# A change to a kernel

A Trainium2 kernel in Tile. Each change is traced through the code before it is run; then its result is given, and at the end why.

## The inputs

From the reference program:

~~~python
D_MODEL = 1024
BATCH = 1
SEQ = 512
DEPTH = 2
N_MIXERS = 4
EPS = 1e-6
Q_BLOCK = 128
D_FF = 4 * D_MODEL
DSA_HEADS = 8
DSA_HEAD_DIM = D_MODEL // DSA_HEADS
IDX_HEADS = 8
IDX_DIM = 64
TOPK_MAX = 256
DSA_IN = 3 * D_MODEL + IDX_HEADS * IDX_DIM + IDX_DIM + IDX_HEADS
CONV_WIDTH = 31
MLA_HEADS = 16
MLA_Q_LORA = 384
MLA_KV_LORA = 256
MLA_NOPE = 64
MLA_ROPE = 32
MLA_V = 64
ROPE_THETA = 10000.0
MLA_IN = MLA_Q_LORA + MLA_KV_LORA + MLA_ROPE
GDN_HEADS = 8
GDN_DK = 128
GDN_DV = 128
GDN_CONV = 4
GDN_CHUNK = 64
GDN_HK = GDN_HEADS * GDN_DK
GDN_HV = GDN_HEADS * GDN_DV
GDN_IN = 2 * GDN_HK + 2 * GDN_HV + 2 * GDN_HEADS
kernel_name = 'hybrid_dsa_conformer_mla_gdn_trunk'
_first_inputs = setup_inputs
_narrow_inputs = setup_inputs
~~~

The reference program's inputs, by name, type and shape:

~~~text
x: float32 [1, 512, 1024]
norm_mix_g: float32 [2, 1024]
norm_mlp_g: float32 [2, 1024]
final_g: float32 [1024]
mlp_w1: float32 [2, 1024, 4096]
mlp_w2: float32 [2, 4096, 1024]
dsa_w_in: float32 [1, 1024, 3656]
dsa_idx_k_g: float32 [1, 64]
dsa_idx_k_b: float32 [1, 64]
dsa_w_out: float32 [1, 1024, 1024]
conv_w_pw1: float32 [1, 1024, 2048]
conv_b_pw1: float32 [1, 2048]
conv_w_dw: float32 [1, 31, 1024]
conv_b_dw: float32 [1, 1024]
conv_ln_g: float32 [1, 1024]
conv_ln_b: float32 [1, 1024]
conv_w_pw2: float32 [1, 1024, 1024]
conv_b_pw2: float32 [1, 1024]
mla_w_in: float32 [0, 1024, 672]
mla_q_norm_g: float32 [0, 384]
mla_w_uq: float32 [0, 384, 1536]
mla_kv_norm_g: float32 [0, 256]
mla_w_ukv: float32 [0, 256, 2048]
mla_w_out: float32 [0, 1024, 1024]
gdn_w_in: float32 [0, 1024, 4112]
gdn_conv_w: float32 [0, 4, 3072]
gdn_a_log: float32 [0, 8]
gdn_dt_bias: float32 [0, 8]
gdn_o_norm_g: float32 [0, 128]
gdn_w_out: float32 [0, 1024, 1024]
~~~

## The kernel

This version passes the check below. Parts that the changes do not touch are left out, as marked.

~~~python
from contextlib import ExitStack
from itertools import islice
import concourse.bass as bass
import concourse.tile as tile
from concourse import mybir
from concourse.masks import make_identity
from concourse._compat import with_exitstack
F32 = mybir.dt.float32
F32R = mybir.dt.float32r
AF = mybir.ActivationFunctionType
OP = mybir.AluOpType
PSUM = bass.MemoryType.PSUM
PE = mybir.EngineType.PE
ACT = mybir.EngineType.Activation
DVE = mybir.EngineType.DVE
P = 128
S = 512
D = 1024
KC = D // P
NB = S // P
DFF = 4096
H = 8
IH = 8
ID = 64
TOPK = 128
TAPS = 31
PAD = TAPS - 1
EPS = 1e-6
NEG = -3.0e38
TAKEN = -3.3e38
CUT = -3.2e38
TAPS0 = ((3, 5), (2, 7), (3, 7), (3, 6), (4, 9), (4, 7), (6, 1), (6, 2))
TAPS1 = {5: (6, 5), 6: (6, 2), 7: (6, 3)}
ASIDE = (0, 6, 7)
WHOLE = 5
ROW = 512
FILL = 64
HS = S // 2
LATE = ((4, 5, 6), (0, 2, 3, 7), (1,))
# ... lines 40 to 47 left out
):
    nc = tc.nc
    small = ctx.enter_context(tc.tile_pool(name="small", bufs=1))
    const = ctx.enter_context(tc.tile_pool(name="const", bufs=1))
    resid = ctx.enter_context(tc.tile_pool(name="resid", bufs=1))
    wraw = ctx.enter_context(tc.tile_pool(name="wraw", bufs=2))
    tmp = ctx.enter_context(tc.tile_pool(name="tmp", bufs=3))
    acc = ctx.enter_context(tc.tile_pool(name="acc", bufs=4, space=PSUM))
    def whole(n):
        return -(-4 * n // ROW) * ROW // 4
    def rows(w):
        return w.rearrange("(k p) c -> p k c", p=P)
    def load(w, k0, kn, c0, cn):
        t = wraw.tile([P, kn, cn], F32, tag="wraw", name="wraw")
        nc.sync.dma_start(t, rows(w)[:, k0:k0 + kn, c0:c0 + cn])
        return t
    wsplit = []
    def split(src, eng=None, pool=None, tag="w", bufs=None):
        a, b = src.shape[1], src.shape[2]
        hi, lo = ((pool or wsplit[-1]).tile([P, whole(a * b)], F32R, tag=tag + x, name=tag + x, bufs=bufs)
                  [:, :a * b].rearrange("p (a b) -> p a b", a=a) for x in ("hi", "lo"))
        nc.scalar.activation(hi, src, AF.Copy)
        (eng or nc.vector).tensor_sub(lo, src, hi.bitcast(F32))
        return hi, lo
    def mm3(ps, wh, wl, xh, xl, start, stop):
        nc.tensor.matmul(ps, wh, xh, start=start, stop=False)
        nc.tensor.matmul(ps, wh, xl, start=False, stop=False)
        nc.tensor.matmul(ps, wl, xh, start=False, stop=stop)
    def table(func, src):
        t = small.tile([P, 8], F32, tag="v", name="table", bufs=3)
        nc.scalar.activation(t[:, 0:1], src[:, 0:1], func)
    def bank(name="mm"):
        return acc.tile([P, S], F32, tag="mm", name=name)
    def proj(w, x2, eng=None, off=0):
        raws, pools = {}, {}
        def unit(j, kh):
            i = (j + off) // 2
            j0, j1 = max(2 * i - off, 0), min(2 * i - off + 2, KC)
            if i not in raws:
                if len(raws) > 1:
                    raws.pop(next(iter(raws)))
                raws[i] = load(w, 0, KC, j0 * P, (j1 - j0) * P)
            return split(raws[i][:, kh * 4:kh * 4 + 4, (j - j0) * P:(j - j0 + 1) * P], eng, pools.get(j),
                         bufs=4 if j in pools else None)
        def block(js, cs=slice(0, S), kept=None, pss=None, ks=range(KC), first=True, last=True):
            kept = {} if kept is None else kept
            pss = pss or [bank() for _ in js]
            for n, k in enumerate(ks):
                kh = k // 4
                for j in js:
                    if (j, kh) not in kept:
                        kept[j, kh] = unit(j, kh)
                xh, xl = x2[k]
                for j, ps in zip(js, pss):
                    hi, lo = kept[j, kh]
                    mm3(ps[:, cs], hi[:, k % 4, :], lo[:, k % 4, :], xh[:, cs], xl[:, cs],
                        first and n == 0, last and n == len(ks) - 1)
            return pss
        block.unit, block.pools = unit, pools
        return block
    ones_d = small.tile([P, FILL // 4], F32, name="ones_d")
    nc.gpsimd.memset(ones_d, 1.0 / D)
    ident = const.tile([P, P], F32, name="ident")
    make_identity(nc, ident)
    ones = const.tile([P, P], F32, name="ones")
    nc.gpsimd.memset(ones, 1.0)
    ones_p = const.tile([P, P], F32, name="ones_p")
    nc.gpsimd.memset(ones_p, 1.0 / P)
    mhalf = small.tile([P, 8], F32, name="mhalf")
    nc.gpsimd.memset(mhalf, -0.5)
    pm0 = small.tile([P, 2 * KC], F32, name="pm0")
    pv = const.tile([P, P], F32, name="pv")
    cw = const.tile([P, 2 * P], F32, name="cw")[:, :KC * TAPS].rearrange("p (c t) -> p c t", t=TAPS)
    hT_all = resid.tile([P, KC, S], F32, name="hT")
    hT = [hT_all[:, c] for c in range(KC)]
    ghi = [resid.tile([P, S], F32R, name=f"ghi{c}") for c in range(KC)]
    glo = [resid.tile([P, S], F32R, name=f"glo{c}") for c in range(KC)]
    g2 = list(zip(ghi, glo))
    vecs = {}
    def vec(name, c=0):
        if name == "mix":
            return pm0[:, c:c + 1]
        return pv[:, vecs[name] + c:vecs[name] + c + 1]
    def scaled(c, g, src=None, cs=slice(0, S)):
        src = hT[c][:, cs] if src is None else src
        nc.scalar.activation(ghi[c][:, cs], src, AF.Copy, scale=g)
        nc.vector.scalar_tensor_tensor(glo[c][:, cs], src, g, ghi[c][:, cs].bitcast(F32),
                                       op0=OP.mult, op1=OP.subtract)
    def inv_root(ps, n, scale, name):
        v = small.tile([P, 8], F32, tag="v", name="v", bufs=3)
        nc.vector.tensor_scalar(v[:, :n], ps, scale, EPS, op0=OP.mult, op1=OP.add)
        r = small.tile([P, 8], F32, tag=name, name=name, bufs=1)
        nc.gpsimd.tensor_tensor(r[:, :n], v[:, :n], mhalf[:, :n], op=OP.pow)
        return r[:, :n]
    def broadcast(cols, n, ps):
        dg = tmp.tile([P, NB, P], F32, tag="sq", name="diag")
        for b in range(n):
            nc.vector.tensor_scalar(dg[:, b, :], ident, cols[:, b:b + 1], None, op0=OP.mult)
            nc.tensor.matmul(ps[:, b * P:(b + 1) * P], ones, dg[:, b, :], start=True, stop=True)
        t = tmp.tile([P, S], F32, tag="rmsb", name="rmsb", bufs=1)
        nc.scalar.activation(t[:, :n * P], ps[:, :n * P], AF.Copy)
        return t
    def rms_start():
        return [tmp.tile([P, S], F32, tag="ss", name="ss", bufs=1), {}]
    def rms_add(st, c, cs=slice(0, S)):
        sq = tmp.tile([P, S], F32, tag="sq", name="sq")
        nc.scalar.activation(sq[:, cs], hT[c][:, cs], AF.Square)
        ss, seen = st
        if cs.start not in seen:
            seen[cs.start] = sq
        elif seen[cs.start] is not None:
            nc.gpsimd.tensor_add(ss[:, cs], seen[cs.start][:, cs], sq[:, cs])
            seen[cs.start] = None
        else:
            nc.gpsimd.tensor_add(ss[:, cs], ss[:, cs], sq[:, cs])
    def rms_cols(st, ps=None):
        ps = ps or bank("rms_ps")
        for b in range(NB):
            nc.tensor.matmul(ps[:, b:b + 1], st[0][:, b * P:(b + 1) * P], ones[:, 0:1], start=True, stop=True)
        return inv_root(ps[:, :NB], NB, 1.0 / D, "rms")
    w_in = dsa_w_in[0]
    with tc.tile_pool(name="wsplit_att", bufs=5) as ws, \
            tc.tile_pool(name="att", bufs=1) as att, \
            tc.tile_pool(name="att_ps", bufs=2, space=PSUM) as att_ps:
        wsplit.append(ws)
        def lg():
            return att_ps.tile([P, S], F32, tag="lg", name="lg")
        def misc():
            return att_ps.tile([P, S], F32, tag="misc", name="misc")
        tri = att.tile([P, P], F32, name="tri")
# ... lines 178 to 181 left out
        ki_h = att.tile([P, S], F32R, name="ki_h")
        ki_l = att.tile([P, S], F32R, name="ki_l")
        wi = small.tile([P, NB, IH], F32, name="wi")
        score = [None] + [att.tile([P, (i + 1) * P], F32, name=f"score{i}") for i in range(1, NB)]
        def ev():
            return att.tile([P, S], F32, tag="ev", name="ev", bufs=3)
        pr = {kind: proj(w_in[:, c0:c0 + D], g2, nc.gpsimd, off=1) for kind, c0 in (("k", D), ("q", 0))}
        def evac2(ps, th, tl, cs=slice(0, S), eng=nc.vector):
            f = ev()[:, cs]
            nc.vector.tensor_mul(f, ps[:, cs], rrow[0][:, cs])
            nc.scalar.activation(th, f, AF.Copy)
            eng.tensor_sub(tl, f, th.bitcast(F32))
        qi, rrow = [], []
        def q_end(j):
            qh = att.tile([P, S - P], F32R, tag="qh", name="qh", bufs=4)
            ql = att.tile([P, S - P], F32R, tag="ql", name="ql", bufs=4)
            evac2(q_ps[j], qh, ql, slice(P, S))
            qi.append((qh, ql))
        vps, v_raw = {}, {}
        def v_parts(half, kb):
            ws = {}
            for k, b in kb:
                if k not in ws:
# ... lines 205 to 210 left out
                    if k == KC - 1:
                        v_raw.clear()
                if b not in vps:
                    vps[b] = bank(f"vps{b}")
                hi, lo = ws[k]
                tb = slice(b * P, (b + 1) * P)
                mm3(vps[b], ghi[k][:, tb], glo[k][:, tb], hi[:, 0, :], lo[:, 0, :], k == 0, k == KC - 1)
                yield
        def v_all(ks):
            return [(k, b) for k in ks for b in range(NB)]
        with tc.tile_pool(name="setup", bufs=1) as setup:
            warm = small.tile([P, 8], F32, name="warm")
            nc.scalar.activation(warm, mhalf, AF.Copy)
            idle = setup.tile([P, 2 * P], F32, name="idle")
            nc.vector.memset(idle, 0.0)
            idle_ps = lg()
            for _ in range(3):
                nc.tensor.matmul(idle_ps[:, :2 * P], idle[:, :P], idle, start=True, stop=True)
            vm = setup.tile([2 * KC, P], F32, name="vm")
            nc.scalar.dma_start(vm, norm_mix_g.rearrange("l (c p) -> (l c) p", p=P))
# ... lines 231 to 233 left out
            for i in range(4):
                xs.append(setup.tile([P, NB, 2 * P], F32, name=f"xs{i}"))
                nc.sync.dma_start(xs[i], xv[:, :, i * 2 * P:(i + 1) * 2 * P])
                t = setup.tile([P, whole(2 * nx)], F32, name=f"xw{i}")
                xw.append(t[:, :2 * nx].rearrange("p (k c) -> p k c", k=2))
                nc.scalar.dma_start(xw[i], rows(w_in)[:, 2 * i:2 * i + 2, 3 * D:])
            vr = setup.tile([P, P], F32, name="vr")
            nc.gpsimd.memset(vr, 0.0)
            n = 0
            for name, a in (("ikg", dsa_idx_k_g), ("ikb", dsa_idx_k_b)):
# ... lines 244 to 253 left out
            cwr = setup.tile([TAPS, D], F32, name="cwr")
# ... lines 255 to 259 left out
            def stream(k):
                hi, lo = split(xw[k // 2][:, k % 2:k % 2 + 1, 2 * P:], nc.gpsimd, setup, "xw", 2)
                hi, lo = hi[:, 0, :], lo[:, 0, :]
                first, last = k == 0, k == KC - 1
                mm3(k_ps[:nkw], hi[:, 2 * P:], lo[:, 2 * P:], ghi[k], glo[k], first, last)
                for j in range(2):
                    js = slice(j * P, (j + 1) * P)
                    mm3(q_ps[j][:, P:], hi[:, js], lo[:, js], ghi[k][:, P:], glo[k][:, P:], first, last)
            for c in range(KC):
                ps = (lg if c == 2 else misc)()
                for b in range(NB):
                    nc.tensor.transpose(ps[:, b * P:(b + 1) * P],
# ... lines 272 to 282 left out
            ssq = small.tile([P, NB, 4], F32, name="ssq")
            for i in range(4):
                for b in range(NB):
                    sq = tmp.tile([P, S], F32, tag="sq", name="sq")
                    nc.scalar.activation(sq[:, :2 * P], xs[i][:, b, :], AF.Square, accum_out=ssq[:, b, i:i + 1])
            ss = small.tile([P, NB], F32, name="ss0")
            nc.vector.reduce_sum(ss, ssq, axis=mybir.AxisListType.X)
            rcol = inv_root(ss, NB, 1.0 / D, "rms")
            rrow.append(broadcast(rcol, NB, misc()))
            pv_ps = misc()
            nc.tensor.transpose(pv_ps[:, :P], vr, ident)
            nc.vector.tensor_copy(pv, pv_ps[:, :P])
            def q_rest(j):
                q_ps.append(lg())
                for k2 in range(0, KC, 2):
                    hi, lo = split(xw[k2 // 2][:, :, (j - 2) * P:(j - 1) * P], None, setup, "xv", 2)
                    for z in range(2):
                        k = k2 + z
                        mm3(q_ps[j][:, P:], hi[:, z, :], lo[:, z, :], ghi[k][:, P:], glo[k][:, P:],
                            k == 0, k == KC - 1)
            q_end(0)
# ... lines 304 to 307 left out
            kt = setup.tile([P, whole(NB * nkw)], F32, name="kt")[:, :NB * nkw].rearrange("p (b d) -> p b d", b=NB)
            nc.vector.tensor_mul(kt, kt_ps, rcol.unsqueeze(2).to_broadcast([P, NB, nkw]))
            mu = small.tile([P, NB], F32, name="mu")
            nc.vector.reduce_sum(mu, kt[:, :, :ID], axis=mybir.AxisListType.X)
            nc.vector.tensor_scalar(mu, mu, 1.0 / ID, None, op0=OP.mult)
            kc = setup.tile([P, NB, ID], F32, name="kc")
            nc.vector.tensor_sub(kc, kt[:, :, :ID], mu.unsqueeze(2).to_broadcast([P, NB, ID]))
            ksq = setup.tile([P, NB, ID], F32, name="ksq")
            nc.vector.tensor_mul(ksq, kc, kc)
            var = small.tile([P, NB], F32, name="var")
            nc.vector.reduce_sum(var, ksq, axis=mybir.AxisListType.X)
            kr = inv_root(var, NB, 1.0 / ID, "kr")
            kn = ev().rearrange("p (b r d) -> p b r d", b=NB, r=2)
            for r in range(2):
                nc.vector.tensor_mul(kn[:, :, r, :], kc, kr.unsqueeze(2).to_broadcast([P, NB, ID]))
            nc.vector.tensor_scalar(wi, kt[:, :, ID:], IH ** -0.5 * ID ** -0.5, None, op0=OP.mult)
            q_rest(2)
            q_rest(3)
# ... lines 326 to 336 left out
            kif = ev()
            nc.vector.tensor_scalar(kif, kn_ps, vec("ikg"), vec("ikb"), op0=OP.mult, op1=OP.add)
            nc.scalar.activation(ki_h, kif, AF.Copy)
            nc.vector.tensor_sub(ki_l, kif, ki_h.bitcast(F32))
# ... lines 341 to 343 left out
        with tc.tile_pool(name="heads", bufs=1) as heads:
            vh, vl, v3 = [], [], []
            def v_end():
# ... lines 347 to 349 left out
                for b in range(NB):
                    if b == NB - 1:
                        f = heads.tile([P, S], F32, tag="v3", name="v3")
# ... lines 353 to 357 left out
                    th = heads.tile([P, S], F32R, tag=f"vh{b}", name="vh")
                    tl = heads.tile([P, S], F32R, tag=f"vl{b}", name="vl")
# ... lines 360 to 364 left out
            def slot(kind, h, part):
                return heads.tile([P, S], F32R, tag=f"{kind}{h % 4}{part}", name=f"{kind}{part}")
            def qk_block(kind, h):
                th, tl = slot(kind, h, "h"), slot(kind, h, "l")
                evac2(pr[kind]([h])[0], th, tl, eng=nc.gpsimd)
                qk[kind, h] = th, tl
            with tc.tile_pool(name="idx", bufs=2) as idx:
                def scores(j):
                    qh, ql = qi[j]
                    for i in range(1, NB):
# ... lines 375 to 380 left out
                        for r, sp in enumerate(sps):
                            h = (2 * j + r + IH // 2) % IH
                            w = wi[:, i, h:h + 1]
                            if j + r == 0:
                                nc.vector.tensor_scalar(score[i], sp[:, :n], 0.0, w, op0=OP.max, op1=OP.mult)
                            else:
                                rl = idx.tile([P, S], F32, tag="rl", name="rl", bufs=2)
                                nc.scalar.activation(rl[:, :n], sp[:, :n], AF.Relu)
                                nc.vector.scalar_tensor_tensor(score[i], rl[:, :n], w, score[i],
                                                               op0=OP.mult, op1=OP.add)
                            yield
                def topk(rounds):
                    for _ in rounds:
                        m8s = []
                        for i in range(1, NB):
                            m8s.append(small.tile([P, 8], F32, tag=f"m8{i}", name="m8", bufs=2))
                            nc.vector.max(m8s[-1], score[i])
                        for i in range(1, NB):
                            nc.vector.match_replace(score[i], m8s[i - 1], score[i], TAKEN)
                with tc.manual_schedule(engines={PE}):
                    between = islice(v0, 13)
                    for j in range(IH // 2):
                        for _ in scores(j):
                            next(between, None)
                    for i in range(1, NB):
                        nc.vector.tensor_add(score[i][:, i * P:], score[i][:, i * P:], tri)
# ... lines 407 to 416 left out
                for i in range(1, NB):
                    nc.vector.tensor_scalar(score[i], score[i], CUT, NEG, op0=OP.is_gt, op1=OP.mult)
                bias = [tri] + score[1:]
            with tc.tile_pool(name="att_p", bufs=2) as att_p:
                probs, oT = {}, {}
                def soft(h):
                    kh, kl = qk["k", h]
                    qh, ql = qk["q", h]
                    nm = small.tile([P, NB], F32, tag="nm", name="nm", bufs=2)
                    sm = small.tile([P, NB], F32, tag="sm", name="sm", bufs=2)
                    pm = []
                    for i in range(NB):
# ... lines 429 to 431 left out
                        nw = max(n, 2 * P)
                        mm3(lp[:, :nw], qh[:, q], ql[:, q], kh[:, :nw], kl[:, :nw], True, True)
                        pt = att_p.tile([P, n], F32, tag=f"p{i}", name="p")
                        nc.vector.tensor_tensor_reduce(pt, lp[:, :n], bias[i], op0=OP.add, op1=OP.min,
                                                       scale=-(P ** -0.5), scalar=3.0e38, accum_out=nm[:, i:i + 1])
                        nc.scalar.activation(pt, pt, AF.Exp, bias=nm[:, i:i + 1], scale=-1.0,
                                             accum_out=sm[:, i:i + 1])
                        pm.append(pt)
                    rs = small.tile([P, NB], F32, tag="rs", name="rs", bufs=2)
                    nc.vector.reciprocal(rs, sm)
                    for i in range(NB):
                        nc.vector.tensor_scalar(pm[i], pm[i], rs[:, i:i + 1], None, op0=OP.mult)
                    probs[h] = pm
                def apply(h):
# ... lines 446 to 448 left out
                    for j in range(NB):
# ... lines 450 to 453 left out
                        if j < NB - 1:
                            th = att_p.tile([P, n], F32R, tag=f"pth{j}", name="pth", bufs=1)
                            tl = att_p.tile([P, n], F32R, tag=f"ptl{j}", name="ptl", bufs=1)
                            nc.scalar.activation(th, tp[:, :n], AF.Copy)
                            nc.vector.tensor_sub(tl, tp[:, :n], th.bitcast(F32))
                            mm3(op[:, j * P:], vh[j][:, hc], vl[j][:, hc], th, tl, j == 0, False)
                        else:
                            tf = att_p.tile([P, n], F32, tag="ptf", name="ptf", bufs=1)
                            nc.scalar.activation(tf, tp[:, :n], AF.Copy)
                            nc.tensor.matmul(op[:, j * P:], v3[0][:, hc], tf, start=False, stop=True)
                    if h < 4:
                        th = heads.tile([P, S], F32R, name=f"oh{h}")
                        tl = heads.tile([P, S], F32R, name=f"ol{h}")
                    else:
                        th, tl = slot("q", h, "h"), slot("q", h, "l")
                    nc.scalar.activation(th, op, AF.Copy)
# ... lines 470 to 472 left out
                def wo(j, ks):
                    for k in ks:
                        kh = k // 4
                        if kh not in wo_raw:
                            wo_raw[kh] = load(dsa_w_out[0], kh * 4, 4, 0, S)
                        if j not in wo_ps:
                            wo_ps[j] = bank()
                        if (j, kh) not in wo_units:
                            wo_units[j, kh] = split(wo_raw[kh][:, :, j * P:(j + 1) * P], nc.gpsimd)
                        hi, lo = wo_units[j, kh]
                        mm3(wo_ps[j], hi[:, k % 4, :], lo[:, k % 4, :], *oT[k], k == 0, k == KC - 1)
                soft(0)
                soft(1)
# ... lines 486 to 520 left out
                def wo_end(c, ps):
                    nc.vector.tensor_add(hT[c], ps, hT[c])
                    scaled(c, vec("mlp", c))
                    rms_add(st, c)
# ... lines 525 to 530 left out
    def strassen(pool, y, first_xs, v, u, dbank, rr):
        xs = [[t[:, 2 * i:2 * i + 2] for i in range(4)] for t in first_xs]
        xs += [[pool.tile([P, 5, HS], F32R, name=f"x{part}{i}") for i in range(4)] for part in "hl"]
        xop, vs = {}, {}
        for i in range(4):
            for z, name in enumerate(("b11", "d1")):
                xop[name, i] = xs[0][i][:, z], xs[1][i][:, z]
            for z, name in enumerate(("b21", "b22", "e2", "e3", "e4")):
                xop[name, i] = xs[2][i][:, z], xs[3][i][:, z]
        def parts(src, hi, lo):
            nc.scalar.activation(hi, src, AF.Copy)
            nc.vector.tensor_sub(lo, src, hi.bitcast(F32))
        def hidden(j, ps):
            i = j // 2
            r = tmp.tile([P, S], F32, tag="sq", name="hr")
            nc.vector.scalar_tensor_tensor(r, ps, 0.0, rr[0], op0=OP.max, op1=OP.mult)
            r = r.rearrange("p (h t) -> p h t", h=2)
            if j % 2 == 0:
                vi = vs[i] = v(i)
                nc.scalar.activation(vi[:, 0:3:2], r, AF.Square)
                nc.vector.tensor_sub(vi[:, 1], vi[:, 0], vi[:, 2])
                parts(vi[:, :2], xs[0][i], xs[1][i])
            else:
                vi, ui = vs[i], u(i)
                nc.scalar.activation(ui[:, :2], r, AF.Square)
                nc.vector.scalar_tensor_tensor(ui[:, 2], ui[:, 1], -1.0, vi[:, 1], op0=OP.mult, op1=OP.subtract)
                nc.vector.tensor_sub(ui[:, 3], ui[:, 1], vi[:, 2])
                nc.vector.scalar_tensor_tensor(ui[:, 4], ui[:, 2], -1.0, ui[:, 0], op0=OP.mult, op1=OP.subtract)
                parts(ui, xs[2][i], xs[3][i])
        def down(w, fresh=False, complete=lambda t, half: None, amid=lambda: None):
            def raw(r, k, tag=None):
                t = (pool if tag else wraw).tile([P, 4, S], F32, tag=tag or "wraw", name="wraw", bufs=2)
                nc.sync.dma_start(t, rows(w)[:, k:KC:2, r * S:(r + 1) * S])
                return t
            a = {"a11": raw(0, 0), "a21": raw(1, 0), "a22": raw(1, 1, "wd")}
            banks, seen = {}, set()
            def product(bk, wn, xn, start):
                for k in range(4):
                    if wn == "a22" and k == 2:
                        amid()
                    hi, lo = split(a[wn][:, k:k + 1, :])
                    xh, xl = xop[xn, k]
                    for z in range(2):
                        if (bk, z) not in banks:
                            banks[bk, z] = bank(bk) if bk == "al" else dbank(bk)
                        zs = slice(z * P, (z + 1) * P)
                        for n, (l, m) in enumerate(((xh, hi), (xl, hi), (xh, lo))):
                            nc.tensor.matmul(banks[bk, z], l[:, zs], m[:, 0, :], start=start and k == n == 0,
                                             stop=k == 3 and n == 2, skip_group_check=not start)
            def to(bk, t, half, sign):
                for z in range(2):
                    o = y[2 * t + z][:, half * S:(half + 1) * S]
                    if fresh and (t, half) not in seen:
                        nc.scalar.activation(o, banks[bk, z], AF.Copy, scale=float(sign))
                    else:
                        (nc.vector.tensor_add if sign > 0 else nc.vector.tensor_sub)(o, o, banks[bk, z])
                seen.add((t, half))
            product("al", "a11", "b11", True)
            to("al", 0, 0, 1)
            s = a["s"] = pool.tile([P, 4, S], F32, tag="wd", name="ws", bufs=2)
            nc.vector.tensor_add(s, a["a21"], a["a22"])
            product("ga", "s", "d1", True)
            to("ga", 1, 1, -1)
            nc.vector.tensor_add(s, s, a["a11"])
            nc.vector.tensor_add(a["a21"], a["a21"], a["a11"])
            a["a12"] = raw(0, 1)
            product("al", "s", "e2", False)
            to("al", 1, 0, 1)
            product("be", "a12", "b21", True)
            to("be", 0, 0, 1)
            complete(0, 0)
            product("al", "a21", "e3", False)
            to("al", 1, 1, -1)
            complete(1, 1)
            nc.vector.tensor_add(s, s, a["a12"])
            product("ga", "s", "b22", False)
            to("ga", 1, 0, 1)
            complete(1, 0)
            product("al", "a22", "e4", False)
            to("al", 0, 1, -1)
            complete(0, 1)
        return hidden, down
    NG = DFF // D
    aproj, gproj = (proj(conv_w_pw1[0][:, i * D:(i + 1) * D], g2, off=1) for i in range(2))
    pw1, pw1_kept = [], ({}, {})
    def pw1_first(k):
        for i, p in enumerate((aproj, gproj)):
            if k == 0:
                pw1_kept[i].update(((0, kh), p.unit(0, kh)) for kh in range(2))
            ps = p([0], kept=pw1_kept[i], pss=pw1[i:i + 1], ks=(k,), first=k == 0, last=k == KC - 1)
            if k == 0:
                pw1.extend(ps)
    wsplit.append(ctx.enter_context(tc.tile_pool(name="wsplit_mid", bufs=8)))
    conv_ctx = ExitStack()
    late = conv_ctx.enter_context(tc.tile_pool(name="late", bufs=1))
    diags = {}
    def stacked_taps():
        for i, cc in enumerate(LATE):
            ns = [max(TAPS0[c][0], TAPS1.get(c, (0, 0))[0]) for c in cc]
            t = late.tile([P, sum(ns), 4, 32], F32, tag=f"late{i}", name=f"diag{i}")
            for c, n in zip(cc, ns):
                diags[c] = t[:, :n]
                t = t[:, n:]
        t = tmp.tile([P, S], F32, tag="sq", name="cw4")
        cw4, sel = t[:, :2 * P], t[:, 2 * P:2 * P + 32]
        nc.gpsimd.tensor_add(sel, ident[:, 0:32], ident[:, 32:64])
        for z in (2, 3):
            nc.gpsimd.tensor_add(sel, sel, ident[:, z * 32:(z + 1) * 32])
        ps = bank("cw4_ps")
        for i in range(2):
            r = tmp.tile([P, S], F32, tag="sq", name="cwr")[:, :P].rearrange("p (s i) -> p s i", s=4)
            if i:
                nc.gpsimd.memset(r, 0.0)
            for a in range(4 - i):
                t = 16 * i + 4 * a
                nc.sync.dma_start(r[a * 32:(a + 1) * 32],
                                  conv_w_dw[0][t:t + 4].rearrange("s (g i) -> g s i", i=32))
            nc.tensor.transpose(ps[:, i * P:(i + 1) * P], r.rearrange("p s i -> p (s i)"), ident)
        nc.vector.tensor_copy(cw4, ps[:, :2 * P])
        for c in range(KC):
            for a in range(diags[c].shape[1]):
                k0 = a * 32 + 4 * c
                nc.gpsimd.tensor_mul(diags[c][:, a], sel.unsqueeze(1).to_broadcast([P, 4, 32]),
                                     cw4[:, k0:k0 + 4].unsqueeze(2).to_broadcast([P, 4, 32]))
    with tc.tile_pool(name="m1", bufs=1) as m1, \
            tc.tile_pool(name="m1_ps", bufs=4, space=PSUM) as m1_ps:
        def d1bank(name):
            return m1_ps.tile([P, S], F32, tag="dn", name=name)
        y1 = [m1.tile([P, D], F32, name=f"y1{b}") for b in range(NB)]
        rr = []
        hidden1, down1 = strassen(m1, y1,
                                  [late.tile([P, 8, HS], F32R, tag=f"late{z}", name=f"x{z}") for z in range(2)],
                                  lambda i: m1.tile([P, 3, HS], F32, tag="v", name="v"),
                                  lambda i: m1.tile([P, 5, HS], F32, tag="u", name="u"), d1bank, rr)
        def turned(c):
            ps = d1bank("yt")
            for b in range(NB):
                nc.tensor.transpose(ps[:, b * P:(b + 1) * P], y1[b][:, c * P:(c + 1) * P], ident)
            nc.vector.tensor_add(hT[c], ps, hT[c])
            scaled(c, vec("mix", KC + c))
            rms_add(st, c)
        def all_turned(cc):
            for c in cc:
                turned(c)
        def taps_made(t, half):
            if t == half == 0:
                stacked_taps()
        with tc.manual_schedule(engines={PE}):
            for g in range(NG):
                up, first = proj(mlp_w1[0][:, g * D:(g + 1) * D], g2), []
                if g == 0:
                    first += up([0])
                    cols = rms_cols(st)
                    first += up([1])
                    rr.append(broadcast(cols, NB, bank("bc")))
                for j in range(KC):
                    hidden1(j, first[j] if j < len(first) else up([j])[0])
                w2 = mlp_w2[0][g * D:(g + 1) * D, :]
                if g < NG - 1:
                    down1(w2, g == 0)
            st = rms_start()
            down1(w2, False, taps_made, lambda: all_turned(range(4)))
            for k in range(4):
                pw1_first(k)
            all_turned(range(4, KC))
            aps = aproj([1], kept=pw1_kept[0], ks=range(4), last=False)
            for k in range(4, KC):
                pw1_first(k)
            ps = bank("rms_ps")
            cols = rms_cols(st, ps)
            aproj([1], kept=pw1_kept[0], pss=aps, ks=range(4, KC), first=False)
            rr = [broadcast(cols, NB, ps)]
            table(AF.Sigmoid, ghi[KC - 1].bitcast(F32))
    halves = [slice(0, HS), slice(HS, S)]
    with tc.tile_pool(name="cv", bufs=1) as cv, \
            tc.tile_pool(name="dram", bufs=1, space=bass.MemoryType.DRAM) as dram, \
            tc.tile_pool(name="cv_ps", bufs=2, space=PSUM) as cv_ps:
        us = [cv.tile([P, PAD + S], F32, name=f"u{c}") for c in range(KC)]
        for u in us:
            nc.gpsimd.memset(u[:, :PAD], 0.0)
        vs = [u[:, :S] for u in us]
        with tc.tile_pool(name="cv_t", bufs=2) as cv_t:
            def cbank():
                return cv_ps.tile([P, S], F32, tag="conv", name="pw2")
            def gated(c, aps, gps, cs=slice(0, S)):
                tg = cv_t.tile([P, S], F32, tag="tg", name="tg")[:, cs]
                nc.vector.tensor_mul(tg, gps[:, cs], rr[0][:, cs])
                nc.scalar.activation(tg, tg, AF.Sigmoid, bias=vec("bpw1", KC + c))
                ta = cv_t.tile([P, S], F32, tag="ta", name="ta", bufs=1)[:, cs]
                nc.vector.tensor_mul(ta, aps[:, cs], rr[0][:, cs])
                nc.vector.scalar_tensor_tensor(us[c][:, PAD + cs.start:PAD + cs.stop], ta, vec("bpw1", c), tg,
                                               op0=OP.add, op1=OP.mult)
            pilot = cv.tile([P, S], F32, name="pilot")
            def taps(c, cs, npe, npool):
# ... lines 725 to 728 left out
                def sh(t, more=0):
                    return u[:, cs.start + t:cs.stop + t + more]
                def wt(t):
                    return cw[:, c, t:t + 1]
                w = n + 4 * (npe - 1)
                flat = dram.tile([P, w + 3], F32, name=f"flat{c}_{cs.start}")
                nc.sync.dma_start(flat, sh(0, w + 3 - n))
                sh4 = cv_t.tile([P, 4, S + 4 * (TAPS // 4 - 1)], F32, tag="sh4", name="sh4")
# ... lines 737 to 739 left out
                cps = cv_ps.tile([P, S], F32, tag="conv", name="conv")[:, :n]
# ... lines 741 to 744 left out
                pa = cv_t.tile([P, S], F32, tag="pa", name="pa", bufs=5)[:, :n]
                for t in range(p0, d0):
                    pt = pa if t == p0 else cv_t.tile([P, S], F32, tag="pt", name="pt", bufs=4)[:, :n]
                    if t == p0:
                        nc.scalar.activation(pt, sh(t), AF.Identity, bias=vec("bdw", c), scale=wt(t))
                    else:
                        nc.scalar.activation(pt, sh(t), AF.Copy, scale=wt(t))
                    if t > p0:
                        nc.gpsimd.tensor_add(pa, pa, pt)
                if c:
                    if npool:
                        nc.gpsimd.tensor_add(pa, pa, pilot[:, cs])
                    else:
                        nc.scalar.activation(pa, pilot[:, cs], AF.Identity, bias=vec("bdw", c))
                if c in ASIDE:
                    for t in range(d0, TAPS):
                        nc.vector.scalar_tensor_tensor(pa, sh(t), wt(t), pa, op0=OP.mult, op1=OP.add)
                    nc.vector.tensor_add(v, cps, pa)
                else:
                    for t in range(d0, TAPS - 1):
                        nc.vector.scalar_tensor_tensor(cps, sh(t), wt(t), cps, op0=OP.mult, op1=OP.add)
                    nc.vector.tensor_add(cps, cps, pa)
                    nc.vector.scalar_tensor_tensor(v, sh(TAPS - 1), wt(TAPS - 1), cps, op0=OP.mult, op1=OP.add)
            cols_ps = cv_ps.tile([P, S], F32, name="cols", bufs=1)[:, :2 * NB].rearrange("p (i b) -> p i b", i=2)
            run = [cv.tile([P, S], F32, name=f"run{i}") for i in range(2)]
            def stat(c, cs):
                v = vs[c][:, cs]
                if c == 0:
                    ps = cv_ps.tile([P, S], F32, name="pilot_ps", bufs=1)
                    nc.tensor.matmul(ps, ones_p, v, start=True, stop=True)
                    nc.scalar.activation(pilot, ps, AF.Copy, scale=-1.0)
                    nc.vector.tensor_add(v, v, pilot)
                sq = tmp.tile([P, S], F32, tag="sq", name="sq")[:, cs] if c else run[1]
                nc.scalar.activation(sq, v, AF.Square)
                for i, t in enumerate((v, sq)):
                    r = run[i][:, cs]
                    if c:
                        nc.gpsimd.tensor_add(r, vs[0][:, cs] if c == 1 and i == 0 else r, t)
                    if c == KC - 1:
                        for b in range((cs.stop - cs.start) // P):
                            nc.tensor.matmul(cols_ps[:, i, cs.start // P + b:cs.start // P + b + 1],
                                             r[:, b * P:(b + 1) * P], ones_d[:, 0:1], start=True, stop=True)
            def norm_scales(cs, between=lambda: None):
                b0, nb = cs.start // P, HS // P
                st = small.tile([P, 2, nb], F32, tag="st", name="st", bufs=2)
                nc.vector.tensor_copy(st, cols_ps[:, :, b0:b0 + nb])
                d2 = small.tile([P, nb], F32, tag="d2", name="d2", bufs=2)
                nc.vector.tensor_mul(d2, st[:, 0], st[:, 0])
                nc.vector.tensor_sub(d2, st[:, 1], d2)
                lr = inv_root(d2, nb, 1.0, "lr")
                between()
                ps = bank("lnb")
                dg = tmp.tile([P, NB, P], F32, tag="sq", name="diag")
                for i, t in enumerate((st[:, 0], lr)):
                    for b in range(nb):
                        nc.vector.tensor_scalar(dg[:, i * nb + b, :], ident, t[:, b:b + 1], None, op0=OP.mult)
                        nc.tensor.matmul(ps[:, (i * nb + b) * P:(i * nb + b + 1) * P], ones, dg[:, i * nb + b, :],
                                         start=True, stop=True)
                dr = cv_t.tile([P, S], F32, tag="ta", name="dr", bufs=1)
                nc.scalar.activation(dr, ps, AF.Copy)
# ... lines 805 to 818 left out
            def first(c):
                cs = slice(0, S) if c < WHOLE else halves[0]
                taps(c, cs, *TAPS0[c])
                stat(c, cs)
# ... lines 823 to 825 left out
            def pw1_half(c, cs):
                gated(c, *(p([c], cs, k)[0] for p, k in zip((aproj, gproj), halved)), cs)
            for c in range(KC):
                if c < WHOLE:
                    gated(c, *(pw1 if c == 0 else (aps if c == 1 else aproj([c])) + gproj([c])))
                else:
                    pw1_half(c, halves[0])
                if c:
# ... lines 834 to 841 left out
            def second(c):
                taps(c, halves[1], *TAPS1[c])
                stat(c, halves[1])
# ... lines 845 to 847 left out
            def pw2_end(j, ps, cs):
                nc.vector.scalar_tensor_tensor(hT[j][:, cs], ps, vec("bpw2", j), hT[j][:, cs],
                                               op0=OP.add, op1=OP.add)
                rms_add(st, j, cs)
            def pw2_run(js, cs, kept, banks=(bank, bank, bank, bank)):
                pss = pw2(js, cs, kept, [f() for f in banks[:len(js)]])
                for j, ps in zip(js, pss):
                    pw2_end(j, ps[:, cs], cs)
            kept = {}
            pw2_run((0, 1, 2, 3), halves[0], kept)
            for j in range(4, KC):
                for c in {4: (5, 6), 5: (7,)}.get(j, ()):
                    second(c)
                if j < 6:
                    kept.clear()
                pw2_run((j,), halves[0], kept)
            def scaled_first(cc):
                for c in cc:
                    scaled(c, vec("mlp", KC + c), cs=halves[0])
            with tc.manual_schedule(engines={DVE}):
                dr = norm_scales(halves[1], lambda: scaled_first((0, 1)))
                scaled_first(range(2, KC))
            up = proj(mlp_w1[1][:, :D], g2)
# ... lines 871 to 873 left out
            norm(halves[1], dr)
            pw2_run((4, 5, 6, 7), halves[1], kept, (bank, cbank, bank, cbank))
            kept.clear()
            pw2_run((0, 1), halves[1], kept)
            pw2_run((2, 3), halves[1], kept, (cbank, cbank))
            for c in (4, 5, 6, 7, 0, 1, 2, 3):
                scaled(c, vec("mlp", KC + c), cs=halves[1])
            for j in range(2):
                up([j], halves[1], ukept, ahead[j:j + 1], (4, 5, 6, 7, 0, 1, 2, 3))
    conv_ctx.close()
    with tc.tile_pool(name="m2", bufs=1) as m2, \
            tc.tile_pool(name="m2_ps", bufs=4, space=PSUM) as m2_ps:
        y = [m2.tile([P, D], F32, name=f"y{b}") for b in range(NB)]
        fg = m2.tile([P, D], F32, name="fg")
        nc.scalar.dma_start(fg, final_g.rearrange("(o d) -> o d", o=1).to_broadcast([P, D]))
        ysq = small.tile([P, NB, 2], F32, name="ysq")
        fo = {}
        def dbank(name):
            return m2_ps.tile([P, S], F32, tag="dn", name=name)
        for b in range(NB):
            for half in range(2):
                ps = dbank("rt")
                for z in range(4):
                    c = 4 * half + z
                    nc.tensor.transpose(ps[:, z * P:(z + 1) * P], hT[c][:, b * P:(b + 1) * P], ident)
                nc.scalar.activation(y[b][:, half * S:(half + 1) * S], ps, AF.Copy)
        def squares(b, half):
            hs = slice(half * S, (half + 1) * S)
            sq = tmp.tile([P, S], F32, tag="sq", name="sq")
            nc.scalar.activation(sq, y[b][:, hs], AF.Square, accum_out=ysq[:, b, half:half + 1])
            o = y[b][:, hs]
            nc.vector.tensor_mul(o, o, fg[:, hs])
            fo[b, half] = o
        def finish(b):
            s1 = small.tile([P, 1], F32, tag="fs", name="fs", bufs=2)
            nc.vector.tensor_add(s1, ysq[:, b, 0:1], ysq[:, b, 1:2])
            r1 = inv_root(s1, 1, 1.0 / D, f"fr{b}")
            for half, eng in ((0, nc.sync), (1, nc.scalar)):
                o = fo[b, half]
                if half:
                    nc.vector.tensor_scalar(o, o, r1, None, op0=OP.mult)
                else:
                    nc.scalar.activation(o, o, AF.Copy, scale=r1)
                eng.dma_start(out[0, b * P:(b + 1) * P, half * S:(half + 1) * S], o)
        def complete(t, half):
            for z in range(2):
                squares(2 * t + z, half)
            if (t, half) in ((1, 0), (0, 1)):
                for z in range(2):
                    finish(2 * t + z)
        free = hT_all.rearrange("p c (h t) -> p (c h) t", h=2)
        rr = []
        hidden, down = strassen(m2, y, [m2.tile([P, 8, HS], F32R, name=f"x{part}") for part in "hl"],
                                lambda i: free[:, 8 * (i % 2):8 * (i % 2) + 3],
                                lambda i: free[:, 8 * (i % 2) + 3:8 * (i % 2) + 8], dbank, rr)
        with tc.manual_schedule(engines={PE}):
            rr.append(broadcast(rms_cols(st), NB, bank("bc")))
            for g in range(NG):
                if g:
                    up, ahead = proj(mlp_w1[1][:, g * D:(g + 1) * D], g2), []
                for j in range(KC):
                    hidden(j, ahead[j] if j < len(ahead) else up([j])[0])
                down(mlp_w2[1][g * D:(g + 1) * D, :], False, *([complete] if g == NG - 1 else []))
_INS = ['x', 'norm_mix_g', 'norm_mlp_g', 'final_g', 'mlp_w1', 'mlp_w2',
        'dsa_w_in', 'dsa_idx_k_g', 'dsa_idx_k_b', 'dsa_w_out',
        'conv_w_pw1', 'conv_b_pw1', 'conv_w_dw', 'conv_b_dw', 'conv_ln_g', 'conv_ln_b', 'conv_w_pw2', 'conv_b_pw2']
def kernel(**inputs):
    import numpy as _np
    import concourse.bacc as _bacc
    from concourse.bass_utils import run_bass_kernel_spmd as _run
    nc = _bacc.Bacc("TRN2", target_bir_lowering=False, num_devices=1)
    arrays, args = {}, []
    for name in _INS:
        a = _np.ascontiguousarray(inputs[name])
        arrays[f"in_{name}_dram"] = a
        args.append(nc.dram_tensor(f"in_{name}_dram", a.shape, mybir.dt.from_np(a.dtype), kind="ExternalInput").ap())
    args.append(nc.dram_tensor("out_0_dram", (1, S, D), F32, kind="ExternalOutput").ap())
    with tile.TileContext(nc, schedule_with_timeline_sim=True) as tc:
        kernel_body(tc, *args)
    r = _run(nc, [arrays], core_ids=[0])
    return r.results[0]["out_0_dram"]
~~~

## The check

Each version is built for the chip and then run in the instruction-level simulator with its race detector on. The run must end, and the outputs must be finite and agree with the reference within bounds. A version can fail by a data race, a semaphore race, a deadlock, NaN or inf, wrong values, a read of memory that it has not written, or a refusal by the build. The simulator fills memory that was never written with NaN and refuses most reads of bytes that still belong to an earlier tile. Tile gives a tile its slot at its first write; tiles of one tag take their slots in the order in which the code first writes them, while other ready work may be reordered; a deadlock over slots is found when the kernel is built.

## Change 1, to the kernel above

~~~diff
--- before.py
+++ after.py
@@ -557,28 +557,33 @@
                 nc.vector.tensor_sub(ui[:, 3], ui[:, 1], vi[:, 2])
                 nc.vector.scalar_tensor_tensor(ui[:, 4], ui[:, 2], -1.0, ui[:, 0], op0=OP.mult, op1=OP.subtract)
                 parts(ui, xs[2][i], xs[3][i])
-        def down(w, fresh=False, complete=lambda t, half: None, amid=lambda: None):
+        def down(w, fresh=False, complete=lambda t, half, zs: None, amid=None):
             def raw(r, k, tag=None):
                 t = (pool if tag else wraw).tile([P, 4, S], F32, tag=tag or "wraw", name="wraw", bufs=2)
                 nc.sync.dma_start(t, rows(w)[:, k:KC:2, r * S:(r + 1) * S])
                 return t
             a = {"a11": raw(0, 0), "a21": raw(1, 0), "a22": raw(1, 1, "wd")}
             banks, seen = {}, set()
-            def product(bk, wn, xn, start):
+            def product(bk, wn, xn, start, zz=range(2), kept=None):
                 for k in range(4):
-                    if wn == "a22" and k == 2:
+                    if wn == "a22" and k == 2 and amid:
                         amid()
-                    hi, lo = split(a[wn][:, k:k + 1, :])
+                    if kept is None or k not in kept:
+                        hi, lo = split(a[wn][:, k:k + 1, :])
+                        if kept is not None:
+                            kept[k] = hi, lo
+                    else:
+                        hi, lo = kept[k]
                     xh, xl = xop[xn, k]
-                    for z in range(2):
+                    for z in zz:
                         if (bk, z) not in banks:
                             banks[bk, z] = bank(bk) if bk == "al" else dbank(bk)
                         zs = slice(z * P, (z + 1) * P)
                         for n, (l, m) in enumerate(((xh, hi), (xl, hi), (xh, lo))):
                             nc.tensor.matmul(banks[bk, z], l[:, zs], m[:, 0, :], start=start and k == n == 0,
                                              stop=k == 3 and n == 2, skip_group_check=not start)
-            def to(bk, t, half, sign):
-                for z in range(2):
+            def to(bk, t, half, sign, zz=range(2)):
+                for z in zz:
                     o = y[2 * t + z][:, half * S:(half + 1) * S]
                     if fresh and (t, half) not in seen:
                         nc.scalar.activation(o, banks[bk, z], AF.Copy, scale=float(sign))
@@ -598,17 +603,19 @@
             to("al", 1, 0, 1)
             product("be", "a12", "b21", True)
             to("be", 0, 0, 1)
-            complete(0, 0)
+            complete(0, 0, range(2))
             product("al", "a21", "e3", False)
             to("al", 1, 1, -1)
-            complete(1, 1)
+            complete(1, 1, range(2))
             nc.vector.tensor_add(s, s, a["a12"])
             product("ga", "s", "b22", False)
             to("ga", 1, 0, 1)
-            complete(1, 0)
-            product("al", "a22", "e4", False)
-            to("al", 0, 1, -1)
-            complete(0, 1)
+            complete(1, 0, range(2))
+            kept = {}
+            for zz in (range(2),) if amid else ((0,), (1,)):
+                product("al", "a22", "e4", False, zz, kept)
+                to("al", 0, 1, -1, zz)
+                complete(0, 1, zz)
         return hidden, down
     NG = DFF // D
     aproj, gproj = (proj(conv_w_pw1[0][:, i * D:(i + 1) * D], g2, off=1) for i in range(2))
@@ -672,7 +679,7 @@
         def all_turned(cc):
             for c in cc:
                 turned(c)
-        def taps_made(t, half):
+        def taps_made(t, half, zz):
             if t == half == 0:
                 stacked_taps()
         with tc.manual_schedule(engines={PE}):
@@ -887,7 +894,7 @@
         fg = m2.tile([P, D], F32, name="fg")
         nc.scalar.dma_start(fg, final_g.rearrange("(o d) -> o d", o=1).to_broadcast([P, D]))
         ysq = small.tile([P, NB, 2], F32, name="ysq")
-        fo = {}
+        fo, ms = {}, {}
         def dbank(name):
             return m2_ps.tile([P, S], F32, tag="dn", name=name)
         for b in range(NB):
@@ -902,12 +909,14 @@
             sq = tmp.tile([P, S], F32, tag="sq", name="sq")
             nc.scalar.activation(sq, y[b][:, hs], AF.Square, accum_out=ysq[:, b, half:half + 1])
             o = y[b][:, hs]
+            q = ysq[:, b, half:half + 1]
+            nc.vector.tensor_scalar(q, q, 1.0 / D, ms.get(b, EPS), op0=OP.mult, op1=OP.add)
+            ms[b] = q
             nc.vector.tensor_mul(o, o, fg[:, hs])
             fo[b, half] = o
         def finish(b):
-            s1 = small.tile([P, 1], F32, tag="fs", name="fs", bufs=2)
-            nc.vector.tensor_add(s1, ysq[:, b, 0:1], ysq[:, b, 1:2])
-            r1 = inv_root(s1, 1, 1.0 / D, f"fr{b}")
+            r1 = small.tile([P, 1], F32, tag=f"fr{b}", name="fr", bufs=1)
+            nc.gpsimd.tensor_tensor(r1, ms[b], mhalf[:, :1], op=OP.pow)
             for half, eng in ((0, nc.sync), (1, nc.scalar)):
                 o = fo[b, half]
                 if half:
@@ -915,11 +924,11 @@
                 else:
                     nc.scalar.activation(o, o, AF.Copy, scale=r1)
                 eng.dma_start(out[0, b * P:(b + 1) * P, half * S:(half + 1) * S], o)
-        def complete(t, half):
-            for z in range(2):
+        def complete(t, half, zz):
+            for z in zz:
                 squares(2 * t + z, half)
             if (t, half) in ((1, 0), (0, 1)):
-                for z in range(2):
+                for z in zz:
                     finish(2 * t + z)
         free = hT_all.rearrange("p c (h t) -> p (c h) t", h=2)
         rr = []
~~~

### Trace

1. The diff, hunk by hunk.
 - `down` signature: the default `complete` takes three arguments, and `amid` defaults to `None`.
 - `product`: gains `zz` and `kept`. It touches the split tiles (`whi`, `wlo`) and the banks `al`, `be`, `ga`.
 - `to`: gains `zz`, and `seen.add((t, half))` stays at its end. It touches `y[2*t+z]`.
 - Tail of `down`: the last product and `to` run once with both z if `amid` is given, else once per z.
 - `taps_made`: takes a third argument.
 - `fo, ms = {}, {}`: new dictionary of [P, 1] slices of `ysq`.
 - `squares`: a new in-place `tensor_scalar` on `ysq[:, b, half:half+1]`.
 - `finish`: the add and `inv_root` give way to one tile `fr{b}` of [P, 1] and one GpSimd `pow`.
 - `complete` in the m2 phase: loops over `zz`.

2. Argument counts. `complete(0, 0, range(2))`, `complete(1, 1, range(2))`, `complete(1, 0, range(2))` and `complete(0, 1, zz)` each pass three. The default lambda, `taps_made(t, half, zz)` and m2's `complete(t, half, zz)` all take three. Closed.

3. Which calls split the last product? `down1(w2, g == 0)` for g = 0, 1, 2 has `amid=None`, so `zz` runs (0,) then (1,). `down1(w2, False, taps_made, lambda: all_turned(range(4)))` has `amid`, so one pass with `range(2)`. All four m2 calls have `amid=None` and split. `amid()` is guarded by `and amid`, so None is never called.

4. Do the kept split tiles survive the second pass? With z = 0, k = 0..3 makes four `whi`/`wlo` pairs from `wsplit_mid`, whose `bufs` is 8. With z = 1 all four keys are in `kept`, so no split is made. Between the two passes only `to` and `complete` run. In m2 those use `sq`, `fr{b}` and `ysq`, none of them tag `whi` or `wlo`. Four live pairs fit in eight slots, and later splits of that tag are written in code after the z = 1 matmuls. No slot cycle arises.

5. PSUM in the split product. `start=False` for `a22`, so each matmul adds onto `banks["al", z]`, where the earlier `al` products left the bits set; `start and k == n == 0` is false throughout. For z = 0 the 12 matmuls go to `al` bank 0 and then `to` reads it; for z = 1 they go to `al` bank 1. These are two tiles, hence two banks, so VectorE reading bank z = 0 while TensorE writes bank z = 1 is a different-bank pair, which the Trainium skill's page "PSUM — Partial Sum Buffer" states runs clean. Closed for conflicts.

6. The `to` bookkeeping. The test is `if fresh and (t, half) not in seen`, and the key carries no z. Before the change one call covered z = 0 and z = 1, and the add came after both. Run `down1(w2, True)` for g = 0 by hand:
 - `to("al", 0, 0, 1)`: key (0,0) absent, Copy into `y1[0]` and `y1[1]` columns 0..511, then added.
 - `to("ga", 1, 1, -1)`: Copy into `y1[2]`, `y1[3]` columns 512..1023.
 - `to("al", 1, 0, 1)`: Copy into `y1[2]`, `y1[3]` columns 0..511.
 - `to("be", 0, 0, 1)`, `to("al", 1, 1, -1)` and `to("ga", 1, 0, 1)`: keys present, vector add or sub over written bytes.
 - `to("al", 0, 1, -1, (0,))`: key (0,1) absent, Copy with scale -1 into `y1[0]` columns 512..1023; then `seen.add((0, 1))`.
 - `to("al", 0, 1, -1, (1,))`: the key is now present, so the else branch runs `nc.vector.tensor_sub(o, o, banks["al", 1])` with `o = y1[1][:, 512:1024]`.

7. Who wrote `y1[1][:, 512:1024]` before that read? `y1` tiles come from `m1.tile([P, D], F32, name=f"y1{b}")`, with no memset. `y1[1]` is written at (t = 0, z = 1) only. The earlier writes with t = 0 are both half 0, so they cover columns 0..511. No other printed line writes `y1` before g = 0; `hidden1` writes `vi`, `ui` and `xs`, and `turned` only reads, later. Columns 512..1023 of `y1[1]`, 2048 bytes in each of 128 partitions, are therefore read with no write under that tile. The bytes were either never written (NaN) or hold an earlier tile's data, since the att pools closed before m1 opened. Either way the instruction reads memory it has no right to. This happens on every schedule, because the choice is made in Python while the code is traced.

8. Do the later groups repeat it? For g = 1 and 2 `fresh` is False, so every `to` adds onto existing bytes; they only carry the bad value on. m2's calls pass `False`, and `y` is filled by the `rt` transposes with `nc.scalar.activation(y[b][...], ps, AF.Copy)` for both halves, so the split is sound there.

9. The statistics in `squares`. For b = 0, 1 half 0 is first: q0 = s0/D + EPS, `ms[b] = q0`; then half 1: q1 = s1/D + q0. For b = 2, 3 half 1 comes first by `complete(1, 1, ...)`, then half 0 adds onto it. `finish` raises the last `ms[b]` to -0.5, which equals (s0+s1)/D + EPS to that power. EPS is added once. `ms.get(b, EPS)` as `scalar2` is an immediate or a [P, 1] fp32 operand in SBUF, which the VectorE page allows as a scalar operand. The accumulator output of `sq` is written before the in-place scale, an ordinary tracked dependency. Closed.

10. `finish` per z. `(t, half)` is (1,0) with both z, then (0,1) with one z each. `fo[b, 0]` and `fo[b, 1]` both exist by then: for b = 0 they come from `complete(0, 0, ...)` and the `squares` call just before. `r1` is [P, 1], tag `fr0`..`fr3`, one slot each and written once. The GpSimd `pow` reads `ms[b]` and `mhalf[:, :1]`, all SBUF. Memory use falls rather than grows. Closed.

11. Weighing. The argument changes, kept splits, banks and statistics close. One fault stands and is certain: in the first `down1`, the z = 1 half of the final `to` sees a key that z = 0 just added, and subtracts from `y1[1][:, 512:1024]`, which nothing wrote. Nothing before it in the program is expected to fail, and the build has no printed reason to refuse. A NaN or wrong value would be only its consequence, so the forecast is a read of unwritten or stale-tile memory.

Verdict before the run: it reads memory that it has not written, or goes out of bounds (chance of passing: 2 in 100).

### Result

The version read memory that it had not written, or went out of bounds.

~~~text
RuntimeError: Attempt to read data for sbuf tensor y11_2803 (id: 548) accessed memory that's potentially conflicting with
  - vh_2174 (line 358, id: 441)
~~~

## Trying a fix

Steps 6 and 7 found this. In the message, `y11_2803` (id 548) is `y1[1]`, and `vh_2174` (line 358, id 441) is the earlier tile whose bytes it took over. The bookkeeping in `to` has to distinguish z; `fo` and `ms` already carry `b`.

~~~diff
--- before.py
+++ after.py
@@ -586,9 +586,9 @@
                 for z in zz:
                     o = y[2 * t + z][:, half * S:(half + 1) * S]
-                    if fresh and (t, half) not in seen:
+                    if fresh and (t, z, half) not in seen:
                         nc.scalar.activation(o, banks[bk, z], AF.Copy, scale=float(sign))
                     else:
                         (nc.vector.tensor_add if sign > 0 else nc.vector.tensor_sub)(o, o, banks[bk, z])
-                seen.add((t, half))
+                    seen.add((t, z, half))
             product("al", "a11", "b11", True)
             to("al", 0, 0, 1)
~~~

Each of the eight (t, z, half) regions of `y1` now gets its Copy first, `y1[1][:, 512:1024]` included, and only later calls add or subtract. The patch adds no tile or instruction. What remains is a fault hidden behind the first, in the m2 statistics or in the four split pairs kept among eight slots; steps 4, 9 and 10 hold for both, so passing is likely. Chance of passing: 93 in 100.

The patched version passed the check.

The patched version passed, which bears out the cause and shows nothing behind it that the check refuses; it was not run on a chip. The patch cures the fault: each region of `y1` is copied before anything is added to it. It gives up nothing, since the split product, the per-z `complete` and the new statistics all stay. The two edits ran together, so neither is proven alone.

## Why change 1 failed

The rule comes from the check: for most reads, this `tensor_sub`'s included, bytes must be written under their own tile before they are read. In the passing kernel one `to` call copied both z before `seen.add((t, half))`, so a key without z was enough.

A chip would be harmed, by the code: stale bytes would enter `y1[1]`, be added to by later groups and reach `hT` through `turned`. Not run on a chip.

The trace in hindsight. The forecast was right. Steps 6 and 7 decided it, by running the `to` calls of the first group and finding no writer for `y1[1][:, 512:1024]`. The message settles step 7's open choice between NaN and an earlier tile's data: the bytes belonged to `vh`. The patched version keeps the new `squares`, `finish` and per-z `complete`, so the check raised nothing against steps 9 and 10, nor against the kept splits and bank use of steps 4 and 5, which it still runs in every call of `down` without `amid`.

To carry over. When one call that covers several tiles is split into a call per tile, check that each first-write flag set inside it is keyed by the tile too, or is set only after the last of those calls, and trace by hand the split calls in which the flag chooses write over accumulate.
